# A change to a kernel

A Trainium2 kernel in raw Bass. Each change is traced through the code before it is run; then its result is given, and at the end why.

## The inputs

From the reference program:

~~~python
D_MODEL = 1024
BATCH = 1
SEQ = 256
DEPTH = 2
F32 = jnp.float32
RMS_EPS = 1e-6
NEG = -1e30
N_ATTN_HEADS = 8
ATTN_HEAD_DIM = 64
ATTN_WIDTH = N_ATTN_HEADS * ATTN_HEAD_DIM
REL_BUCKETS = 32
REL_MAX_DIST = 1024
SSD_HEADS = 24
SSD_HEAD_DIM = 64
SSD_INNER = SSD_HEADS * SSD_HEAD_DIM
SSD_GROUPS = 4
SSD_STATE = 128
SSD_CONV = 4
SSD_CHUNK = 128
SSD_XBC = SSD_INNER + 2 * SSD_GROUPS * SSD_STATE
SWA_KV_HEADS = 2
SWA_WINDOW = 128
SWA_BLOCK = 128
GDN_HEADS = 12
GDN_HEAD_DIM = 128
GDN_INNER = GDN_HEADS * GDN_HEAD_DIM
GDN_CONV = 4
GDN_CHUNK = 64
MOBA_BLOCK = 256
MOBA_TOPK = 3
MOBA_QBLOCK = 128
FFN_DIM = 2816
FFN_CONV = 3
MIX_WIDTH = SSD_INNER + ATTN_WIDTH
AB_SIZES = (SSD_INNER, SSD_XBC, SSD_HEADS, ATTN_WIDTH, SWA_KV_HEADS * ATTN_HEAD_DIM, SWA_KV_HEADS * ATTN_HEAD_DIM)
AB_COLS = sum(AB_SIZES)
AB_SPLITS = tuple(int(v) for v in np.cumsum(AB_SIZES)[:-1])
CD_COLS = sum(CD_SIZES)
CD_SPLITS = tuple(int(v) for v in np.cumsum(CD_SIZES)[:-1])
~~~

The reference program's inputs, by name, type and shape:

~~~text
x: float32 [1, 256, 1024]
c: float32 [1, 1024]
rel_bias: float32 [32, 8]
norm_w: float32 [2, 4, 1024]
ada_w: float32 [2, 1024, 6144]
ada_b: float32 [2, 6144]
ab_w_in: float32 [1, 1024, 4888]
ab_w_out: float32 [1, 2048, 1024]
ssd_conv_w: float32 [1, 4, 2560]
ssd_conv_b: float32 [1, 2560]
ssd_dt_bias: float32 [1, 24]
ssd_a_log: float32 [1, 24]
ssd_d: float32 [1, 24]
ssd_norm_w: float32 [1, 1536]
swa_sinks: float32 [1, 8]
cd_w_in: float32 [1, 1024, 7704]
cd_w_out: float32 [1, 2048, 1024]
gdn_conv_w: float32 [1, 4, 4608]
gdn_dt_bias: float32 [1, 12]
gdn_a_log: float32 [1, 12]
gdn_norm_w: float32 [1, 128]
ffn_w_up: float32 [2, 1024, 5632]
ffn_conv_w: float32 [2, 3, 5632]
ffn_conv_b: float32 [2, 5632]
ffn_w_down: float32 [2, 2816, 1024]
~~~

## The kernel

This version passes the check below. Parts that the changes do not touch are left out, as marked.

~~~python
from contextlib import ExitStack
import numpy as np
import concourse.bass as bass
from concourse import mybir
F32 = mybir.dt.float32
F32R = mybir.dt.float32r
ACT = mybir.ActivationFunctionType
ALU = mybir.AluOpType
AX = mybir.AxisListType
ds = bass.ds
P = 128
D_MODEL, SEQ = 1024, 256
DT = D_MODEL // P
NB = SEQ // P
# ... lines 15 to 17 left out
GH, GD, GC = 12, 128, 64
# ... lines 19 to 21 left out
XBC_T, ZT, GQ_T, MIX_T = 20, 12, 36, 16
def layout():
    parts, n = {}, 0
    for name, count in (("dt0", 1), ("conv0", XBC_T), ("q0", 4), ("k0", 1), ("v0", 1), ("z0", ZT), ("out0", MIX_T),
                        ("up0", 2 * FT), ("down0", FT), ("dt1", 1), ("conv1", GQ_T), ("q1", 4), ("k1", 4), ("v1", 4),
                        ("z1", ZT), ("out1", MIX_T), ("up1", 2 * FT), ("down1", FT)):
# ... lines 28 to 30 left out
PARTS, UNITS = layout()
# ... lines 32 to 37 left out
for _name, _rows in (("c", 8), ("ada_b", 96), ("norm", 64), ("conv0_w", 80), ("conv0_b", 20), ("ssd_norm", 12),
                     ("conv1_w", 144), ("gdn_norm", 1), ("up_w", 264), ("up_b", 88)):
    PRM[_name] = PRM_COLS
    PRM_COLS += _rows
PRM_G = -(-PRM_COLS // P)
ROW = {"dt_bias0": 0, "a_log0": 24, "d": 48, "sinks": 72, "dt_bias1": 80, "a_log1": 92}
# ... lines 44 to 50 stand in the diff
    CST_COLS += _n
def constants():
    c = np.zeros((P, CST_COLS), np.float32)
# ... lines 54 to 59 stand in the diff
    put("same_chunk", p // GC == f // GC)
    put("reverse", p + f == P - 1)
    put("keep", np.where(f >= p, -NEG, NEG))
    s, t = p % GC, np.arange(GC)[None, :]
    put("keep_chunk", np.where(t >= s, -NEG, NEG))
    for lv in range(LEVELS):
        b = 1 << lv
        m = (s // (2 * b) == t // (2 * b)) & (s // b % 2 == 0) & (t // b % 2 == 1)
        c[:, CST["level"] + lv * GC:CST["level"] + (lv + 1) * GC] = m
    put("ident_chunk", s == t)
    put("pick", np.broadcast_to(np.arange(255) == 127, (P, 255)))
    put("eps", np.full((P, 1), EPS_COL))
    return c
def bucket_rows():
    starts = [0, 1, 2, 3, 4, 5, 6, 7, 8, 9, 10, 11, 12, 13, 14, 15, 16, 21, 27, 35, 46, 59, 77, 99, 128, 166, 216]
    r = np.zeros((33, 2, 384), np.float32)
# ... lines 76 to 83 left out
def build(nc, w_dram, ada_dram, x_dram, prm_dram, row_dram, cst_dram, bucket_dram, rel_dram, scratch, out_dram):
    with ExitStack() as ctx:
        sem = lambda name: ctx.enter_context(nc.semaphore(name))
        cursor = [-(-nc.sbuf_base // 32) * 32]
        def sb(name, shape, dt=F32, at=None):
            size = int(np.prod(shape[1:])) * 4
            off = cursor[0] if at is None else at
            t = nc.alloc_sbuf_tensor_at(name, [P] + list(shape[1:]), dt, offset=off)
            if at is None:
                cursor[0] += -(-size // 32) * 32
            return t
# ... lines 95 to 98 left out
        KB = 1024
        x = sb("x", [P, NB, D_MODEL])
        h_hi = sb("h_hi", [P, DT, SEQ], F32R)
        h_lo = sb("h_lo", [P, DT, SEQ], F32R)
        raw = sb("raw", [P, 4, 8, P])
        w_hi = sb("w_hi", [P, 4, 4, P], F32R)
        w_lo = sb("w_lo", [P, 4, 4, P], F32R)
        cst = sb("cst", [P, CST_COLS])
        prm = sb("prm", [P, PRM_G * P])
        rows = sb("rows", [P, ROW_COLS])
# ... lines 109 to 115 stand in the diff
        arena = region(78 * KB)
        extra = region(12 * KB)
        ada_rows = sb("ada_rows", [P, 2, P], at=extra)
        ada_first = sb("ada_first", [P, 4, 8, P], at=arena + 62 * KB)
        ada_ssd = sb("ada_ssd", [P, 4, 8, P], at=at_hi)
        ada_long = sb("ada_long", [P, 8, 8, P], at=arena + 30 * KB)
        ada_out1 = sb("ada_out1", [P, 6, 8, P], at=arena + 12 * KB)
        ada_sum = sb("ada_sum", [P, 2, 2, P], at=extra + 10 * KB)
        assert cursor[0] <= nc.sbuf_usable_end, (cursor[0], nc.sbuf_usable_end)
        conv0 = sb("conv0", [P, XBC_T, SEQ], at=arena)
        conv1 = sb("conv1", [P, GQ_T, SEQ], at=arena)
        convs = (conv0, conv1)
        zs = sb("zs", [P, ZT, SEQ], at=arena + 36 * KB)
        y_junk = sb("y_junk", [P, NB, 2, 512], at=arena)
        x_junk = sb("x_junk", [P, NB, D_MODEL], at=arena)
        yr = sb("yr", [P, DT, SEQ], at=arena)
        yn = sb("yn", [P, NB, 2, 512], at=arena + 8 * KB)
        diag = sb("diag", [P, NB, P], at=arena + 22 * KB)
# ... lines 134 to 143 left out
        scores = sb("scores", [P, AH, 384], at=at_hi)
        probs_t = sb("probs_t", [P, 2, 384], at=at_hi + 12 * KB)
        att_q = sb("att_q", [P, 4, SEQ], at=at_lo)
        att_k = sb("att_k", [P, 4, SEQ], at=at_lo + 4 * KB)
        att_v = sb("att_v", [P, NB, 512], at=at_lo + 8 * KB)
        bias = sb("bias", [P, AH, SEQ], at=arena + 48 * KB)
        hankels = (sb("hankel0", [P, AH, SEQ], at=arena + 20 * KB), sb("hankel1", [P, AH, SEQ], at=at_hi))
        xs_tok = sb("xs_tok", [P, NB, 1536], at=arena + 20 * KB)
        b_tok = sb("b_tok", [P, SSD_G, P], at=arena + 32 * KB)
        cb = sb("cb", [P, NB, SSD_G, P], at=arena + 48 * KB)
# ... lines 154 to 163 left out
        NS = NB * GH
        v_tok = sb("v_tok", [P, NB, GH, GD], at=arena + 48 * KB)
        k_tok = sb("k_tok", [P, NB, GH, GD], at=arena + 24 * KB)
        attn_t = sb("attn_t", [P, NS, GC], at=arena + 60 * KB)
        state = sb("state", [P, GH, GD], at=arena + 72 * KB)
        dec = sb("dec", [P, NS, GC], at=at_hi)
        sys_t = sb("sys_t", [P, NS, GC], at=at_hi + 6 * KB)
        inv = sb("inv", [P, NS, GC], at=at_hi + 12 * KB)
        step_y = sb("step_y", [P, NS, GC], at=at_hi)
        inv_t = sb("inv_t", [P, NS, GC], at=at_lo + 12 * KB)
        inv_t_bd = sb("inv_t_bd", [P, NS, P], at=at_lo)
        off_bd = sb("off_bd", [P, NS, P], at=arena + 66 * KB)
        egc = sb("egc", [P, NS, P], at=extra)
        step_y_bd = sb("step_y_bd", [P, NS, P], at=extra)
        g_sq = sb("g_sq", [P, 3, 2, SEQ], at=extra)
        resid = sb("resid", [P, 2, 2, 4, GD], at=at_hi)
        v_new = sb("v_new", [P, 2, 3, 4, GD], at=at_lo)
        o_tok = sb("o_tok", [P, NB, GH, GD], at=arena + 48 * KB)
        o_sq = sb("o_sq", [P, NB, GH, GD], at=extra)
        o_t = sb("o_t", [P, 3, 4, P], at=arena)
        PB = [ctx.enter_context(nc.psum_tensor(f"proj{i}", [P, 512], F32)) for i in range(4)]
        AB = [ctx.enter_context(nc.psum_tensor(f"acc{i}", [P, 512], F32)) for i in range(4)]
        BANKS = PB + AB
        ada_ps = AB[3]
        def C(name, a=0, n=None, p0=0, p1=P):
            n = n or 128
            return cst[p0:p1, CST[name] + a:CST[name] + a + n]
        EPS = cst[:, CST["eps"]:CST["eps"] + 1]
        acc = lambda k: AB[k // 2][:, (k % 2) * SEQ:(k % 2 + 1) * SEQ]
        y_bank = lambda a, b: AB[2 * b + a]
# ... lines 194 to 211 left out
        copied = sem("copied")
# ... lines 213 to 233 left out
        c_ks_mm, c_resid, c_tr_mm, c_vnew, c_o_mm, c_o, c_u_mm, c_state = (
            sem(n) for n in ("scan_ks_mm", "scan_resid", "scan_tr_mm", "scan_vnew", "scan_o_mm", "scan_o", "scan_u_mm", "scan_state"))
        o_sqd, o_root, o_scaled, o_turned, o_mixed, o_rounded = (
            sem(n) for n in ("o_sqd", "o_root", "o_scaled", "o_turned", "o_mixed", "o_rounded"))
# ... lines 238 to 240 left out
        for name, (n0, cnt) in PARTS.items():
            key = {"dt": (dt_read, 1), "conv": (conv_taps, 3), "up": (up_taps, 2)}.get(name[:-1], (copied, 1))
# ... lines 243 to 248 left out
        def bank_id(n):
            name = next(q for q, (n0, cnt) in PARTS.items() if n0 <= n < n0 + cnt)
            if name == "z1":
                return 6
            return n % 4 if name[:-1] in ("dt", "conv", "up") else n % 2
        banks = {n: BANKS[bank_id(n)] for n in freed}
        before = {n: max((m for m in freed if m < n and bank_id(m) == bank_id(n)), default=None) for n in freed}
# ... lines 256 to 273 left out
            size = ADA_RINGS[units_]
            ring = ada_long if size == 8 else ada_out1 if size == 6 else ada_ssd if units_[0] == 28 else ada_first
            return ring[:, m % size:m % size + count], size
        quad_rows = lambda i: (PB[2 - i % 2] if i < 4 else PB[3])[:, P * (i % 2 + 1):P * (i % 2 + 2)]
        ada_pair = lambda m: ADA_SUMMED.index(m) // 2
# ... lines 279 to 285 stand in the diff
        def bc(ap, *shape):
            return ap.broadcast_to(list(shape))
        def one(ap):
            return ap.rearrange("p (a t) -> p a t", a=1)
        last_copy = {q: freed[PARTS[q][0] + PARTS[q][1] - 1][1] for q in ("k0", "v0", "z0", "k1", "v1", "z1")}
        O_BANK = (AB[3], PB[2])
        Y_BANK = (AB[2], AB[3], PB[2])
        POSTS = ("out0", "down0", "out1", "down1")
        G_BANKS = ((PB[0], PB[1]), (PB[1], PB[3]), (PB[0], PB[3]), (PB[1], PB[3]))
        G_ROWS = (g_low, g_low, g_high, g_low)
        ADA_BANK = {"down0": PB[0], "q1": PB[3], "k1": PB[3],
                    "v1": PB[3], "out1": PB[1], "down1": PB[2]}
# ... lines 298 to 303 left out
            ADA_AFTER["down0", k] = 52 + k - 3
        def k_tail(name, k):
            if name == "out1":
                return not 2 <= k < 14
            count = {"down0": 20}.get(name, 4)
# ... lines 309 to 314 stand in the diff
        def _(sp):
            def load_w(n, i=0):
                if n >= 4:
                    sp.wait_ge(w_split, 8 * i + 2 * n - 6)
                sp.dma_start(raw[:, n % 4].rearrange("p (o a) b -> p o (a b)", o=1),
# ... lines 320 to 397 left out
            sp.wait_ge(c_o, 12)
# ... lines 399 to 410 left out
            for q, (b, c) in enumerate(((0, slice(0, D_MODEL)), (1, slice(0, 512)), (1, slice(512, D_MODEL)))):
# ... lines 412 to 415 left out
        def _(pe):
            def mm(out, a, b, start=True, stop=True):
                return pe.matmul(out, a, b, start=start, stop=stop, skip_group_check=True)
# ... lines 419 to 428 left out
            def ada_turn(i):
                pe.wait_ge(ada_copied, i + 1)
                mm(PB[3][:, 4 * i:4 * i + 4], ada_rows[:, i % 2], cst[:, CST["ident"]:CST["ident"] + P:32]).then_inc(ada_added, 4)
# ... lines 432 to 459 left out
            def turn_dt(layer):
                bank = banks[PARTS[f"dt{layer}"][0]]
# ... lines 462 to 563 left out
            def attention(layer):
# ... lines 565 to 569 left out
                pe.wait_ge(copied, last_copy[f"k{layer}"])
                for h in range(AH):
# ... lines 572 to 576 left out
                    mm(AB[h % 3][:, SEQ:SEQ + P], q_[:, 0:P], k_[:, 0:P]).then_inc(s_scored, 1)
# ... lines 578 to 598 left out
                pe.wait_ge(copied, last_copy[f"v{layer}"])
                def values(h):
                    p0, t = AD * (h % 2), h // 2
                    c0 = AD * (h if layer else h // 4)
                    o, pt = O_BANK[t % 2][p0:p0 + AD], probs_t[:, h % 2]
                    pe.wait_ge(s_copied, n8 + h + 1)
                    if t >= 2:
                        pe.wait_ge(s_ready, 4 * layer + t - 1)
                    mm(o[:, 0:P], att_v[:, 0, c0:c0 + AD], pt[:, 2 * P:3 * P])
                    mm(o[:, P:2 * P], att_v[:, 0, c0:c0 + AD], pt[:, 0:P], True, False)
                    mm(o[:, P:2 * P], att_v[:, 1, c0:c0 + AD], pt[:, P:2 * P], False, True).then_inc(s_out, 1)
# ... lines 610 to 633 left out
            def ssd():
# ... lines 635 to 639 left out
                for m in range(7):
                    bank = item(m)
# ... lines 642 to 647 left out
                for b in range(NB):
                    bank = item(7 + b)
# ... lines 650 to 656 left out
                mm(PB[2][:, 48:72], C("ones"), S("da", 0, 24)).then_inc(d_cum_mm, 1)
# ... lines 658 to 683 left out
                def group_sums(g):
                    pe.wait_ge(d_sq, g + 1)
                    for k in range(3):
                        for q in range(4):
                            last = mm(PB[2][32 * q:32 * q + 32, 64 * g:64 * g + 64], C("ones", 0, 32), y_sq[:, g, k, 64 * q:64 * q + 64],
# ... lines 689 to 697 left out
                for half in range(2):
                    for q in range(4):
                        out = PB[half][:, :].rearrange("p (g t) -> p g t", g=2)[:, :, 64 * q:64 * q + 64]
                        last = mm(out, bc(C("ident", 32 * q, 1), P, P), group_inv[:, P * half:P * half + P].rearrange("p (g t) -> p g t", g=2))
                    last.then_inc(d_spread, 1)
                accumulate(0, (3,))
            def stacks(out, a, b, m):
                for q in range(8):
                    for j in range(2):
                        last = mm(out[j * GC:j * GC + GC, q * GC:q * GC + GC], a(8 * m + q)[:, j * GC:j * GC + GC], b(8 * m + q))
                return last
            def lengths(n):
                pe.wait_ge(n_sq, n + 1)
                for q in range(2):
                    last = column_sums(PB[2], g_sq[:, n % 3, q], 4 * n + 2 * q, n == 0 and q == 0, n == 11 and q == 1)
                last.then_inc(n_sum, 1)
            def unit_lengths():
                pe.wait_ge(n_inv, 1)
                pe.wait_ge(bias_ready, 2)
                for n in range(12):
                    if n >= 4:
                        pe.wait_ge(n_unit, n - 3)
                    for q in range(2):
                        last = spread_rows(AB[n % 4][:, q * SEQ:q * SEQ + SEQ], S("l2_inv", 4 * n + 2 * q, 2))
                    last.then_inc(n_spread, 1)
                pe.wait_ge(gate_ready, 2)
                either = [bc(C("same_chunk", j * GC, 1), P, P) for j in range(2)]
                for q, summed in enumerate([C("triu_chunk"), C("same_chunk")] + either):
                    last = mm(PB[2][:, 24 * q:24 * q + 24], summed, S("da", 0, 24))
                last.then_inc(g_cum_mm, 1)
                pe.wait_ge(n_unit, 12)
            def gdn():
                pe.wait_ge(g_cum, 1)
                for n in range(6):
                    if n >= 2:
                        pe.wait_ge(g_decay, n - 1)
                    for q in range(4):
                        last = mm(PB[n % 2][:, q * P:q * P + P], bc(S("da", 4 * n + q, 1), P, P), C("triu_chunk"))
                    last.then_inc(g_decay_mm, 1)
                pe.wait_ge(n_unit, 12)
                for n in range(6):
                    if n >= 4:
                        pe.wait_ge(k_copied, n - 3)
                    for q in range(4):
                        b, h = (4 * n + q) // GH, (4 * n + q) % GH
                        last = pe.transpose(AB[n % 4][:, q * P:q * P + P], conv1[:, 12 + h, b * P:b * P + P], C("ident"))
                    last.then_inc(k_turned, 1)
                pe.wait_ge(k_copied, 6)
                for m in range(3):
                    for w, rhs in ((0, 12), (1, 0)):
                        bank = 2 * m + w
                        if bank >= 4:
                            pe.wait_ge(g_gram, bank - 3)
                        for q in range(8):
                            b, h = (8 * m + q) // GH, (8 * m + q) % GH
                            for j in range(2):
                                t = slice(b * P + j * GC, b * P + j * GC + GC)
                                last = mm(AB[bank % 4][j * GC:j * GC + GC, q * GC:q * GC + GC], conv1[:, 12 + h, t],
                                          conv1[:, rhs + h, t])
                        last.then_inc(g_gram_mm, 1)
                of, iv, it = (lambda s: off_bd[:, s]), (lambda s: inv[:, s]), (lambda s: inv_t[:, s])
                it_bd, sy, sy_bd = (lambda s: inv_t_bd[:, s]), (lambda s: step_y[:, s]), (lambda s: step_y_bd[:, s])
                pe.wait_ge(g_decay, 6)
                for lv in range(LEVELS):
                    for m in range(3):
# ... lines 763 to 765 left out
                        stacks(BANKS[m], of, iv if lv else (lambda s: C("ident_chunk", 0, GC)), m).then_inc(i_y_mm, 1)
# ... lines 767 to 769 left out
                    for m in range(3):
                        at = 3 * (lv - 1) + m + 1
                        if at <= ZT:
                            project("z1", some=(at - 1,))
                        if lv < LEVELS - 1:
                            pe.wait_ge(i_y, at)
                            pe.wait_ge(i_bd, at)
                            stacks(BANKS[3 + m], it_bd, sy, m).then_inc(i_z_mm, 1)
                        pe.wait_ge(i_y_bd, at)
# ... lines 779 to 833 stand in the diff
                        accumulate(2, (n // 2,))
                    pe.wait_ge(o_scaled, n + 1)
# ... lines 836 to 842 stand in the diff
            pe.wait_ge(in_landed[1], 16)
            for g in range(PRM_G):
                last = pe.transpose(PB[g // 4][:, (g % 4) * P:(g % 4 + 1) * P], prm_rows[:, g, :], C("ident"))
            last.then_inc(prm_turned, 1)
            pe.wait_ge(c_ready, 1)
# ... lines 848 to 856 left out
            for v in range(2):
                last = mm(PB[2 * v][0:AH, 0:384], rel[0:33, :], bucket[0:33, v, :])
# ... lines 859 to 881 left out
            project("conv1")
# ... lines 883 to 904 left out
        def _(act):
# ... lines 906 to 982 left out
            def copy_unit(fn, dst):
                return lambda k, i, j, ps: act.activation(dst(k), ps, fn).then_inc(copied, 1)
# ... lines 985 to 1008 left out
            def mean_squares(norm):
                for b in range(NB):
# ... lines 1011 to 1015 left out
                    act.activation(x_junk[:, b, 0:w], x[:, b, 0:w], ACT.Square, scale=D_MODEL ** -0.5, accum_out=M("x_ms", b, 1)).then_inc(x_sq, 1)
# ... lines 1017 to 1043 left out
            def attention(layer):
# ... lines 1045 to 1059 left out
                else:
                    stream("v1", some=(2, 3))
                    act.wait_ge(w_used, 2 * (PARTS["v1"][0] + 4))
                    for b in range(NB):
                        act.activation(att_v[:, b], V_BANK[b][:, :], ACT.Copy).then_inc(copied, 2)
                    for m in range(6):
                        act.wait_ge(v_turned, m + 1)
                        b, h = 4 * m // GH, 4 * m % GH
                        act.activation(v_tok[:, b, h:h + 4].rearrange("p a b -> p (a b)"), AB[m % 4][:, :], ACT.Copy).then_inc(v_copied, 1)
                for h in range(AH):
# ... lines 1070 to 1072 left out
                    act.activation(probs_t[:, h % 2], AB[h % 3][:, 0:384], ACT.Copy).then_inc(s_copied, 1)
# ... lines 1074 to 1079 left out
            def gates(layer):
                n = 48 if layer == 0 else 24
                heads = (SSD_H, GH)[layer]
# ... lines 1083 to 1088 left out
            def copy_z(k, i, j, ps):
                act.activation(zs[:, k], ps, ACT.Copy).then_inc(copied, 1)
            def z_to_silu(k, i, j, ps):
                act.activation(zs[:, k], ps, ACT.Silu).then_inc(copied, 1)
            def silu_z():
                act.wait_ge(copied, last_copy["z0"])
                for g in range(4):
                    act.activation(zs[:, 3 * g:3 * g + 3], zs[:, 3 * g:3 * g + 3], ACT.Silu).then_inc(z_silu, 1)
            def ssd():
                flat = lambda ap: ap.rearrange("p a b -> p (a b)")
                def item(m, dst, width=512):
                    act.wait_ge(d_item_mm, m + 1)
                    act.activation(dst, AB[m % 4][:, 0:width], ACT.Copy).then_inc(d_item, 1)
# ... lines 1102 to 1106 left out
                for b in range(NB):
# ... lines 1108 to 1113 left out
                for n in range(12):
                    act.wait_ge(d_diff, n + 1)
                    if n >= 6:
                        act.wait_ge(d_y_mm, n - 1)
                        act.activation(flat(cexp[:, n % 2]), AB[n % 2][:, :], ACT.Exp)
# ... lines 1119 to 1124 left out
                for g in range(SSD_G):
                    act.wait_ge(d_gated, g + 1)
                    act.activation(y_sq[:, g], y_ssd[:, 3 * g:3 * g + 3], ACT.Square).then_inc(d_sq, 1)
# ... lines 1128 to 1131 left out
                act.activation(group_rms[:, :], PB[2][:, 0:256], ACT.Sqrt, bias=EPS, scale=1.0 / 384).then_inc(d_root, 1)
# ... lines 1133 to 1136 left out
            def square(n):
                if n >= 3:
                    act.wait_ge(n_sum, n - 2)
                act.activation(g_sq[:, n % 3], conv1[:, 2 * n:2 * n + 2], ACT.Square).then_inc(n_sq, 1)
# ... lines 1141 to 1146 left out
            def gdn():
                flat = lambda ap: ap.rearrange("p a b -> p (a b)")
                for n in range(6):
                    act.wait_ge(g_diff, n + 1)
                    act.activation(flat(egc[:, 4 * n:4 * n + 4]), PB[n % 2][:, :], ACT.Exp)
                    d_ = flat(dec[:, 4 * n:4 * n + 4])
                    act.activation(d_, d_, ACT.Exp).then_inc(g_decay, 1)
                halves = (slice(0, GC), slice(GC, P))
                def transposed_bd(at, m):
                    act.wait_ge(i_inv, at)
                    for r in halves:
                        last = act.activation(inv_t_bd[r, 8 * m:8 * m + 8, r], inv_t[r, 8 * m:8 * m + 8], ACT.Copy)
# ... lines 1159 to 1162 left out
                for lv in range(1, LEVELS):
                    for m in range(3):
                        s8 = slice(8 * m, 8 * m + 8)
                        act.wait_ge(i_y_mm, 3 * lv + m + 1)
                        if lv < LEVELS - 1:
                            act.activation(flat(step_y[:, s8]), BANKS[m][:, :], ACT.Copy).then_inc(i_y, 1)
                        if lv == 1 and m == 0:
                            act.wait_ge(zeroed, 3)
                        for r in halves:
                            last = act.activation(step_y_bd[r, s8, r], BANKS[m][r, :].rearrange("p (a d) -> p a d", a=8), ACT.Copy)
                        last.then_inc(i_y_bd, 1)
                        if 3 * (lv - 1) + m < ZT:
                            stream("z1", z_to_silu, some=(3 * (lv - 1) + m,))
                    if lv < LEVELS - 2:
# ... lines 1177 to 1188 stand in the diff
                stream("out1", some=(0,))
                for n, (g, b) in enumerate(OUT_STEPS):
                    if n == 3:
                        stream("out1", some=(1,))
                    act.wait_ge(o_mixed, n + 1)
                    act.activation(a_hi[:, 4 * g:4 * g + 4, b * P:b * P + P], o_t[:, n % 3], ACT.Copy).then_inc(o_rounded, 1)
            def key0(k, i, j, ps):
# ... lines 1196 to 1198 left out
                last.then_inc(copied, 1)
            def values(k, i, j, ps):
                act.activation(v_rows[:, :], ps, ACT.Copy).then_inc(v0_copied, 1)
            def turned_values():
                act.wait_ge(v0_turned, 1)
                act.activation(att_v[:, :, 0:P], banks[PARTS["v0"][0]][:, SEQ:2 * SEQ].rearrange("p (b c) -> p b c", b=NB),
                               ACT.Copy).then_inc(copied, 1)
            def mixer(layer):
                stream(f"dt{layer}", lambda k, i, j, ps: act.activation(dt_rows[:, :], ps, ACT.Copy).then_inc(dt_copied, 1))
                conv(layer)
                for q in range(4):
# ... lines 1210 to 1213 left out
                    last = act.activation(bias[:, 2 * q:2 * q + 2].rearrange("p a b -> p (a b)"), AB[q][:, :], ACT.Copy)
                last.then_inc(bias_ready, 1)
                query = lambda k, i, j, ps: act.activation(att_q[:, j], ps, ACT.Copy, scale=AD ** -0.5).then_inc(copied, 1)
# ... lines 1217 to 1219 left out
                else:
# ... lines 1221 to 1224 left out
                    for k in range(8):
# ... lines 1226 to 1232 left out
                        if k == 6:
                            act.wait_ge(n_sum, 12)
                            act.activation(S("l2", 0, 48), PB[2][:, 0:48], ACT.Sqrt, bias=EPS).then_inc(n_root, 1)
                    lengths()
                if layer == 0:
                    stream("v0", values)
# ... lines 1239 to 1263 left out
        def _(dve):
# ... lines 1265 to 1277 left out
            def ada_term(m, k, i=0):
                p = ada_pair(m)
                dst, w, c_ = ada_sum[:, p % 2], ada_slots(m, 2)[0][:, :, k], c_cols[:, k:k + 1]
                if k == 0:
# ... lines 1282 to 1285 left out
                    dve.tensor_scalar(dst, w, c_, None, ALU.mult).then_inc(ada_terms, 1)
                else:
                    dve.wait_ge(ada_terms, 8 * p + k + 16 * i)
                    dve.scalar_tensor_tensor(dst, w, c_, dst, ALU.mult, ALU.add).then_inc(ada_terms, 1)
# ... lines 1290 to 1370 left out
            def read_mods(a, b, bank):
                dve.wait_ge(ada_added, b)
                m = mods[:, :, :, :].rearrange("p l s k -> p (l s k)")
                dve.tensor_tensor(m[:, a:b], bank[:, a:b], prm[:, PRM["ada_b"] + a:PRM["ada_b"] + b], ALU.add).then_inc(mods_read, 1)
# ... lines 1375 to 1422 left out
            def unit_x(norm, b):
                dve.wait_ge(x_root, 2 * norm + b + 1)
                link(dve.reciprocal(M("x_inv", b, 1), M("x_rms", b, 1)))
                dve.tensor_scalar(diag[:, b], C("ident"), M("x_inv", b, 1), None, ALU.mult).then_inc(x_diag, 1)
# ... lines 1427 to 1501 left out
            def ssd():
# ... lines 1503 to 1509 left out
                dve.tensor_tensor(S("tail", 0, 24), PB[2][:, 48:72], S("cum", 0, 24), ALU.subtract).then_inc(d_cum, 1)
# ... lines 1511 to 1575 left out
            def lengths():
                gates(1)
                for n in range(12):
                    dve.wait_ge(n_spread, n + 1)
                    t = conv1[:, 2 * n:2 * n + 2]
                    dve.tensor_tensor(t, t, AB[n % 4][:, :].rearrange("p (a t) -> p a t", a=2), ALU.mult).then_inc(n_unit, 1)
# ... lines 1582 to 1585 left out
                dve.tensor_tensor(S("tail", 0, 24), PB[2][:, 24:48], S("cum", 0, 24), ALU.subtract).then_inc(g_cum, 1)
            def gdn():
                stack = lambda ap, n: bc(ap.rearrange("p (s d) -> p s d", d=1), ap.shape[0], ap.shape[1], n)
                keep = bc(C("keep_chunk", 0, GC).rearrange("p (a d) -> p a d", a=1), P, 4, GC)
                for n in range(6):
                    dve.wait_ge(g_decay_mm, n + 1)
                    ps = PB[n % 2][:, :].rearrange("p (a d) -> p a d", a=4)
                    for j in range(2):
                        r = slice(j * GC, j * GC + GC)
                        last = dve.tensor_tensor(dec[r, 4 * n:4 * n + 4], ps[r, :, r], stack(S("cum", 4 * n, 4, r.start, r.stop), GC), ALU.subtract)
# ... lines 1596 to 1598 left out
                for n in range(6):
                    dve.wait_ge(k_turned, n + 1)
                    b, h = 4 * n // GH, 4 * n % GH
                    dve.tensor_tensor(k_tok[:, b, h:h + 4], AB[n % 4][:, :].rearrange("p (a d) -> p a d", a=4),
                                      stack(S("tail", 4 * n, 4), GD), ALU.mult).then_inc(k_copied, 1)
                ident = bc(C("ident_chunk", 0, GC).rearrange("p (a d) -> p a d", a=1), P, 8, GC)
                three = lambda bank: bank[:, :].rearrange("p (a d) -> p a d", a=8)
                def off_blocks(lv, m):
                    s8 = slice(8 * m, 8 * m + 8)
                    for r in (slice(0, GC), slice(GC, P)):
                        mask = bc(C("level", lv * GC, GC, r.start, r.stop).rearrange("p (a d) -> p a d", a=1), GC, 8, GC)
                        last = dve.tensor_tensor(off_bd[r, s8, r], sys_t[r, s8], mask, ALU.mult)
                    last.then_inc(i_off, 1)
                for m in range(3):
                    s8 = slice(8 * m, 8 * m + 8)
                    dve.wait_ge(g_gram_mm, 2 * m + 1)
                    dve.wait_ge(g_decay, min(6, 2 * m + 2))
                    link(dve.tensor_tensor(sys_t[:, s8], three(AB[2 * m % 4]), dec[:, s8], ALU.mult))
                    link(dve.tensor_tensor(sys_t[:, s8], sys_t[:, s8], stack(S("beta", 8 * m, 8), GC), ALU.mult))
                    dve.sem_inc(g_gram, 1)
                    dve.wait_ge(g_gram_mm, 2 * m + 2)
                    dve.tensor_tensor(attn_t[:, s8], three(AB[(2 * m + 1) % 4]), dec[:, s8], ALU.mult).then_inc(g_gram, 1)
# ... lines 1621 to 1623 left out
                    mask = bc(C("level", 0, GC).rearrange("p (a d) -> p a d", a=1), P, 8, GC)
                    link(dve.tensor_tensor(inv_t[:, s8], sys_t[:, s8], mask, ALU.mult))
                    dve.tensor_tensor(inv_t[:, s8], ident, inv_t[:, s8], ALU.subtract)
                dve.wait_ge(g_gram_mm, 6)
                for b in range(NB):
                    t = conv1[:, 12:12 + GH, b * P:b * P + P]
                    dve.tensor_tensor(t, t, egc[:, b * GH:b * GH + GH], ALU.mult).then_inc(g_scaled, 1)
                for lv in range(LEVELS):
                    if lv == 0:
                        for m in range(3):
                            s8 = slice(8 * m, 8 * m + 8)
                            dve.wait_ge(i_y_mm, m + 1)
                            dve.tensor_tensor(inv[:, s8], ident, three(BANKS[m]), ALU.subtract).then_inc(i_inv, 1)
# ... lines 1637 to 1640 left out
                    if lv:
                        for m in range(3):
                            s8 = slice(8 * m, 8 * m + 8)
                            dve.wait_ge(i_inv, 3 * (lv - 1) + m + 1)
                            if lv < LEVELS - 1:
                                dve.wait_ge(i_z_mm, 3 * (lv - 1) + m + 1)
                                dve.tensor_tensor(inv[:, s8], inv[:, s8], three(BANKS[3 + m]), ALU.subtract)
                            dve.wait_ge(i_zt_mm, 3 * (lv - 1) + m + 1)
                            dve.tensor_tensor(inv_t[:, s8], inv_t[:, s8], three(BANKS[m]), ALU.subtract).then_inc(i_inv, 1)
                            if 3 * (lv - 1) + m < ZT:
                                stream("z1", some=(3 * (lv - 1) + m,))
                def residual(n):
                    c, g = SCAN[n]
                    b, r = c // 2, slice((c % 2) * GC, (c % 2) * GC + GC)
                    if c == 0:
                        if n >= 2:
                            dve.wait_ge(c_tr_mm, n - 1)
                        dve.tensor_copy(resid[r, 0, n % 2], v_tok[r, b, 4 * g:4 * g + 4]).then_inc(c_resid, 1)
                    else:
                        dve.wait_ge(c_ks_mm, n - 2)
                        dve.tensor_tensor(resid[r, c % 2, n % 2], v_tok[r, b, 4 * g:4 * g + 4],
                                          BANKS[0][r, :].rearrange("p (a d) -> p a d", a=4), ALU.subtract).then_inc(c_resid, 1)
                def values(n):
                    c, g = SCAN[n]
                    b, r = c // 2, slice((c % 2) * GC, (c % 2) * GC + GC)
                    dve.wait_ge(c_tr_mm, n + 1)
                    dve.tensor_tensor(v_new[r, c % 2, g], BANKS[2 + n % 2][r, :].rearrange("p (a d) -> p a d", a=4),
                                      stack(S("beta", b * GH + 4 * g, 4, r.start, r.stop), GD), ALU.mult).then_inc(c_vnew, 1)
                def states(n):
                    c, g = SCAN[n]
                    if c == 3:
                        return
                    b, j = c // 2, c % 2
                    dve.wait_ge(c_u_mm, n + 1)
                    if c == 0:
                        dve.tensor_copy(state[:, 4 * g:4 * g + 4], BANKS[6 + n % 2][:, :].rearrange("p (a d) -> p a d", a=4)).then_inc(c_state, 1)
                        return
                    for q in range(4):
                        h = 4 * g + q
                        last = dve.scalar_tensor_tensor(state[:, h], state[:, h], S(f"tot{j}", b * GH + h, 1),
                                                        BANKS[6 + n % 2][:, q * GD:q * GD + GD], ALU.mult, ALU.add)
                    last.then_inc(c_state, 1)
# ... lines 1683 to 1692 stand in the diff
                    g, b = OUT_STEPS[n]
                    dve.wait_ge(o_rounded, n + 1)
                    t = slice(b * P, b * P + P)
                    dve.tensor_tensor(a_lo[:, 4 * g:4 * g + 4, t], o_t[:, n % 3], a_hi[:, 4 * g:4 * g + 4, t].bitcast(F32),
                                      ALU.subtract).then_inc(o_split, 1)
                    if b:
                        dve.wait_ge(o_split, n + 1)
                        dve.sem_inc(mix_ready, 4)
                def scale(n):
                    g, b = OUT_STEPS[n]
                    o = o_tok[:, b, 4 * g:4 * g + 4]
                    dve.tensor_tensor(o, o, stack(S("o_inv", b * GH + 4 * g, 4), GD), ALU.mult).then_inc(o_scaled, 1)
                dve.wait_ge(o_root, 1)
                link(dve.reciprocal(S("o_inv", 0, 24), S("o_rms", 0, 24)))
                dve.wait_ge(c_o, 12)
                dve.wait_ge(copied, last_copy["z1"])
# ... lines 1709 to 1711 left out
                for n, (g, b) in enumerate(OUT_STEPS):
# ... lines 1713 to 1719 left out
                    dve.scalar_tensor_tensor(o_t[:, n % 3], PB[1 + n % 3][:, :].rearrange("p (a t) -> p a t", a=4),
# ... lines 1721 to 1725 left out
            def mixer(layer):
# ... lines 1727 to 1730 left out
                if layer:
# ... lines 1732 to 1734 left out
                    dve.tensor_scalar(S("l2_inv", 0, 24), S("l2_inv", 0, 24), GD ** -0.5, None, ALU.mult).then_inc(n_inv, 1)
# ... lines 1736 to 1738 left out
                if layer == 0:
# ... lines 1740 to 1742 left out
                    read_mods(16, 52, PB[3])
                    for which_ in range(1, 4):
                        make_gain(0, which_, 2)
                else:
                    lengths()
                    attention(1)
                    read_mods(72, 80, PB[3])
# ... lines 1750 to 1753 left out
            dve.tensor_copy(prm[:, 0:512], PB[0][:, :])
            dve.tensor_copy(prm[:, 512:PRM_G * P], PB[1][:, 0:PRM_G * P - 512]).then_inc(prm_ready, 1)
# ... lines 1756 to 1759 left out
            for v in range(2):
                last = dve.tensor_copy(bias_vec[0:AH, v], PB[2 * v][0:AH, 0:384])
            last.then_inc(vec_copied, 1)
            read_mods(0, 16, PB[3])
# ... lines 1764 to 1783 left out
        def _(pool):
# ... lines 1785 to 1789 left out
            for b in range(NB):
                t = conv1[:, 0:GH, b * P:b * P + P]
                pool.tensor_tensor(t, t, egc[:, b * GH:b * GH + GH], ALU.mult).then_inc(g_scaled, 1)
# ... lines 1793 to 1796 left out
            pool.memset(v_new[:, :, :, :, :], 0.0).then_inc(zeroed, 1)
            pool.memset(resid[:, :, :, :, :], 0.0).then_inc(zeroed, 1)
# ... lines 1799 to 1844 left out
~~~

## The check

Each version is built for the chip and then run in the instruction-level simulator with its race detector on. The run must end, and the outputs must be finite and agree with the reference within bounds. A version can fail by a data race, a semaphore race, a deadlock, NaN or inf, wrong values, a read of memory that it has not written, or a refusal by the build. The simulator fills memory that was never written with NaN and refuses most reads of bytes that still belong to an earlier tile.

## Change 1, to the kernel above

~~~diff
--- before.py
+++ after.py
@@ -44,7 +44,7 @@
 ROW_COLS = 104
 LEVELS = 6
 CST, CST_COLS = {}, 0
-for _name, _n in (("ident", 128), ("ones", 128), ("triu", 128), ("triu_chunk", 128), ("same_chunk", 128),
+for _name, _n in (("ident", 128), ("ident_wrap", 64), ("ones", 128), ("triu", 128), ("triu_chunk", 128), ("same_chunk", 128),
                   ("reverse", 128), ("keep", 128), ("keep_chunk", 64), ("level", LEVELS * 64),
                   ("ident_chunk", 64), ("pick", 255), ("eps", 1)):
     CST[_name] = CST_COLS
@@ -54,6 +54,7 @@
     p, f = np.arange(P)[:, None], np.arange(P)[None, :]
     put = lambda name, v: c.__setitem__((slice(None), slice(CST[name], CST[name] + v.shape[1])), v)
     put("ident", np.eye(P))
+    put("ident_wrap", np.eye(P)[:, :64])
     put("ones", np.ones((P, P)))
     put("triu", p <= f)
     put("triu_chunk", (p <= f) & (p // GC == f // GC))
@@ -109,7 +110,7 @@
         mods = sb("mods", [P, 2, 6, DT])
         gain = sb("gain", [P, 2, 4, DT])
         c_cols = sb("c_cols", [P, DT])
-        small = sb("small", [P, 36, 48])
+        small = sb("small", [P, 34, 48])
         at_hi, at_lo = region(22 * KB), region(22 * KB)
         a_hi = sb("a_hi", [P, 22, SEQ], F32R, at=at_hi)
         a_lo = sb("a_lo", [P, 22, SEQ], F32R, at=at_lo)
@@ -279,7 +280,7 @@
         names = {}
         def S(name, a=0, n=48, p0=0, p1=P):
             names.setdefault(name, len(names))
-            assert len(names) <= 36
+            assert len(names) <= 34
             return small[p0:p1, names[name], a:a + n]
         NORM_AT = {"y_ms": 0, "y_part": 4, "y_rms": 6, "y_inv": 8, "x_ms": 10, "x_rms": 12, "x_inv": 14, "root_table": 16, "x_part": 17}
         M = lambda name, a, n: S("norm", NORM_AT[name] + a, n)
@@ -309,6 +310,8 @@
             return k >= count if isinstance(k, int) else count <= 4
         V_BANK = (PB[0], PB[1])
         OUT_STEPS = [(g, b) for g in range(GH // 4) for b in range(NB)]
+        SCAN_O = (PB[1], AB[0], AB[1])
+        row_half = lambda c: slice(c % 2 * GC, c % 2 * GC + GC)
         SCAN = [(c, g) for c in range(SEQ // GC) for g in range(GH // 4)]
         block = ctx.enter_context(nc.Block())
         @block.sync
@@ -779,55 +782,57 @@
                         stacks(BANKS[m], sy_bd, it, m).then_inc(i_zt_mm, 1)
                 pe.wait_ge(i_inv, 3 * LEVELS)
                 pe.wait_ge(g_scaled, 4)
-                def ks(n):
+                def states(n):
                     c, g = SCAN[n]
                     if not c:
                         return
                     pe.wait_ge(c_state, 3 * (c - 1) + g + 1)
                     if n >= 4:
                         pe.wait_ge(c_resid, n)
+                    if n >= 6:
+                        pe.wait_ge(c_o, n - 5)
                     for q in range(4):
                         h = 4 * g + q
-                        last = mm(BANKS[0][(c % 2) * GC:(c % 2) * GC + GC, q * GD:q * GD + GD],
-                                  conv1[:, 12 + h, c * GC:c * GC + GC], state[:, h])
+                        last = mm(BANKS[0][row_half(c), q * GD:q * GD + GD], conv1[:, 12 + h, c * GC:c * GC + GC], state[:, h])
+                        mm(SCAN_O[n % 3][row_half(c + 1), q * GD:q * GD + GD], conv1[:, h, c * GC:c * GC + GC], state[:, h], True, False)
                     last.then_inc(c_ks_mm, 1)
-                def tr(n):
+                def update(n):
                     c, g = SCAN[n]
-                    b, r = c // 2, slice((c % 2) * GC, (c % 2) * GC + GC)
-                    pe.wait_ge(c_resid, n + 1)
-                    if n >= 2:
-                        pe.wait_ge(c_vnew, n - 1)
-                    for q in range(4):
-                        h = 4 * g + q
-                        last = mm(BANKS[2 + n % 2][r, q * GD:q * GD + GD], inv_t[:, b * GH + h], resid[:, c % 2, n % 2, q])
-                    last.then_inc(c_tr_mm, 1)
-                def ou(n):
-                    c, g = SCAN[n]
-                    b, r = c // 2, slice((c % 2) * GC, (c % 2) * GC + GC)
                     pe.wait_ge(c_vnew, n + 1)
-                    if n >= 2:
-                        pe.wait_ge(c_o, n - 1)
-                    for q in range(4):
-                        h = 4 * g + q
-                        o = BANKS[4 + n % 2][r, q * GD:q * GD + GD]
-                        if c:
-                            mm(o, conv1[:, h, c * GC:c * GC + GC], state[:, h], True, False)
-                        last = mm(o, attn_t[:, b * GH + h], v_new[:, c % 2, g, q], not c, True)
-                    last.then_inc(c_o_mm, 1)
                     if c == 3:
                         return
                     if n >= 2:
                         pe.wait_ge(c_state, n - 1)
                     for q in range(4):
-                        last = mm(BANKS[6 + n % 2][:, q * GD:q * GD + GD], k_tok[:, b, 4 * g + q], v_new[:, c % 2, g, q])
+                        last = mm(BANKS[6 + n % 2][:, q * GD:q * GD + GD], k_tok[:, c // 2, 4 * g + q], v_new[:, c % 2, g, q])
                     last.then_inc(c_u_mm, 1)
+                def solve_and_read(n, m):
+                    if n < len(SCAN):
+                        c, g = SCAN[n]
+                        pe.wait_ge(c_resid, n + 1)
+                        if n >= 2:
+                            pe.wait_ge(c_vnew, n - 1)
+                    for q in range(4):
+                        if n < len(SCAN):
+                            h = 4 * g + q
+                            last = mm(BANKS[2 + n % 2][row_half(c), q * GD:q * GD + GD], inv_t[:, c // 2 * GH + h], resid[:, c % 2, n % 2, q])
+                            if q == 3:
+                                last.then_inc(c_tr_mm, 1)
+                        if m >= 0:
+                            c_, g_ = SCAN[m]
+                            h = 4 * g_ + q
+                            last = mm(SCAN_O[m % 3][row_half(c_ + 1), q * GD:q * GD + GD], attn_t[:, c_ // 2 * GH + h],
+                                      v_new[:, c_ % 2, g_, q], not c_, True)
+                            if q == 3:
+                                last.then_inc(c_o_mm, 1)
+                pe.wait_ge(copied, last_copy["z1"])
                 for n in range(len(SCAN) + 2):
                     if n < len(SCAN):
-                        ks(n)
-                    if 0 <= n - 1 < len(SCAN):
-                        tr(n - 1)
+                        states(n)
                     if n >= 2:
-                        ou(n - 2)
+                        update(n - 2)
+                    if n >= 1:
+                        solve_and_read(n - 1, n - 2)
                 pe.wait_ge(c_o, 12)
                 for n, (g, b) in enumerate(OUT_STEPS):
                     if n % 2 == 0:
@@ -836,7 +841,7 @@
                     if n >= 3:
                         pe.wait_ge(o_mixed, n - 2)
                     for q in range(4):
-                        last = pe.transpose(PB[1 + n % 3][:, q * P:q * P + P], o_tok[:, b, 4 * g + q], C("ident"))
+                        last = mm(PB[1 + n % 3][:, q * P:q * P + P], o_tok[:, b, 4 * g + q], C("ident", GC, P))
                     last.then_inc(o_turned, 1)
                 accumulate(2, (3,))
             pe.wait_ge(in_landed[0], 16)
@@ -1177,12 +1182,12 @@
                         for m in range(3):
                             transposed_bd(3 * lv + m + 1, m)
                 for n, (c, g) in enumerate(SCAN):
-                    b, r = c // 2, slice((c % 2) * GC, (c % 2) * GC + GC)
+                    b, r, bank = c // 2, row_half(c + 1), SCAN_O[n % 3]
                     act.wait_ge(c_o_mm, n + 1)
                     for q in range(4):
-                        act.activation(o_sq[r, b, 4 * g + q], BANKS[4 + n % 2][r, q * GD:q * GD + GD], ACT.Square,
+                        act.activation(o_sq[r, b, 4 * g + q], bank[r, q * GD:q * GD + GD], ACT.Square,
                                        accum_out=S("o_rms", b * GH + 4 * g + q, 1, r.start, r.stop)).then_inc(o_sqd, 1)
-                    act.activation(o_tok[r, b, 4 * g:4 * g + 4], BANKS[4 + n % 2][r, :].rearrange("p (a d) -> p a d", a=4),
+                    act.activation(o_tok[r, b, 4 * g:4 * g + 4], bank[r, :].rearrange("p (a d) -> p a d", a=4),
                                    ACT.Copy).then_inc(c_o, 1)
                 act.wait_ge(o_sqd, 48)
                 act.activation(S("o_rms", 0, 24), S("o_rms", 0, 24), ACT.Sqrt, bias=EPS, scale=1.0 / GD).then_inc(o_root, 1)
@@ -1683,10 +1688,10 @@
                 dve.wait_ge(g_tot, 2)
                 dve.wait_ge(zeroed, 5)
                 for n in range(len(SCAN) + 2):
+                    if n >= 2:
+                        values(n - 2)
                     if n < len(SCAN):
                         residual(n)
-                    if 0 <= n - 1 < len(SCAN):
-                        values(n - 1)
                     if n >= 2:
                         states(n - 2)
                 def o_rest(n):
~~~

### Trace

1. Hunks in order.
 - The constant table gains `("ident_wrap", 64)` after `ident`.
 - `put("ident_wrap", ...)` fills it.
 - `small` goes from 36 to 34 slots, and so does the assert.
 - `SCAN_O = (PB[1], AB[0], AB[1])` and `row_half` are added.
 - PE: `ks`/`tr`/`ou` become `states`/`update`/`solve_and_read`. The state term of the output moves early into `SCAN_O`, on the opposite row half. Semaphores touched are c_state, c_resid, c_o, c_ks_mm, c_vnew, c_u_mm, c_tr_mm, c_o_mm and copied.
 - PE: the output transpose becomes a matmul with `C("ident", GC, P)`.
 - ACT: `o_sq`, `o_rms` and `o_tok` are written on rows `row_half(c + 1)`.
 - DVE: `values(n - 2)` now comes before `residual(n)`.

2. Space and constants. `cst` grows by 64*4 = 256 bytes. `small` shrinks by 2*48*4 = 384 bytes, and 34*192 = 6528 is a multiple of 32. The layout is no larger than before. Whether all S names fit in 34 depends on omitted lines, so the assert cannot be settled from here.

3. Does the wrapped identity undo the swap? `C("ident", 64, 128)` reads identity columns 64..127 and then the 64 columns of `ident_wrap`, so rhs[k, j] = 1 where k = (j + 64) % 128. The product gives out[d, j] = o_tok[(j + 64) % 128, d]. Chunk 0 sits on rows 64..127 and lands in columns 0..63, so the tokens come back in order. `o_rms` and `o_inv` share the swapped rows with `o_tok`, and `scale` works row by row. The permutation itself is consistent. Both operands are fp32 in SBUF and the output is 128 columns of one bank, which is legal.

4. Does the new pipeline hang?
 - Trip 0: DVE does residual(0).
 - Trip 1: PE solve(0) needs c_resid 1. DVE does residual(1).
 - Trip 2: DVE values(0) needs c_tr_mm 1 and residual(2) needs c_tr_mm 1. PE update(0) needs c_vnew 1, then solve(1) needs c_resid 2.
 - Trip 3: PE states(3) needs c_state 1, given by DVE states(0) in trip 2 after c_u_mm 1.
 - Trip 6: PE states(6) needs c_state 4 (DVE trip 5, from update(3) in PE trip 5), c_resid 6 (DVE trip 5) and c_o 1 (ACT step 0).
 - Trip 13: update(11) waits c_vnew 12 and returns. solve_and_read(12, 11) skips the solve and raises c_o_mm to 12.
 No cycle appears.

5. Banks. At n = 3 PE writes PB[1] rows 0..63 while ACT may still read step 0 from PB[1] rows 64..127. The Trainium skill's PSUM page says different quadrants of one bank may be accessed together, so this alone is no collision on the chip. At n = 6 rows 64..127 are reused, and `pe.wait_ge(c_o, n - 5)` gives c_o >= 1, which covers step 0's reads. At n = 11 the wait is c_o >= 6, which covers step 5. The wait on `last_copy["z1"]` clears the z1 bank (BANKS[6]) before the first update.

6. Are the four q groups in one SCAN_O bank safe while open? For n = 3, `states` issues `mm(SCAN_O[0][0:64, q*128:...], ..., state[:, h], True, False)` for q = 0, 1, 2, 3. All four carry start in the same bank and quadrants 0 and 1. The attention terms follow in trip 5 with `not c_` = False. By the PSUM page, each first_mm clears the written bits of the whole 2 KiB bank on its quadrants. After q = 3 only columns 384..511 keep theirs. The later matmuls for q = 0, 1 and 2 therefore overwrite the state term, and only q = 3 adds. The removed code started and finished each q back to back, so its later clears did no harm. For c >= 1, three heads in four lose the state contribution. This gives finite, wrong numbers, and applies to nine of the twelve steps.

7. Which bytes does the swapped ACT write hit? `v_tok` is at `arena + 48 * KB` with shape [P, NB, GH, GD]. `o_tok` is at `arena + 48 * KB` with the same shape, so the two are the same memory. Previously chunk c's output replaced chunk c's own v rows, after `residual` had consumed them. Now ACT step 0 (c = 0, g = 0) has r = row_half(1) = 64..127, b = 0, and writes `o_tok[64:128, 0, 0:4]`. DVE residual(3) (c = 1, g = 0) reads `v_tok[64:128, 0, 0:4]`. These bytes are identical.

8. Is that pair ordered in either direction?
 - The ACT write waits only for `c_o_mm >= 1`, raised by PE solve_and_read(1, 0) in trip 2.
 - DVE residual(3) waits `c_ks_mm >= 1`, raised by PE states(3) in trip 3. That comes after c_o_mm 1 in PE program order, so the read cannot be forced before the write.
 - In the other direction, residual(3) would need a chain from c_o >= 1. states(3) waits only c_state 1, because the c_resid wait starts at n = 4 and the c_o wait at n = 6. DVE trip 3 waits c_tr_mm 2 and c_ks_mm 1, and neither follows ACT's c_o.
 The write and the read are unordered on ACT and DVE. An order would not help either: the write first destroys chunk 1's v before it is used.

9. The same question for other steps. Steps 1 and 2 hit residual(4) and residual(5) through groups 1 and 2. residual(4) follows states(4), which waits only c_state and c_resid. Chunk 1 writes rows 0..63 of block 0, whose v was read by residuals 0..2, so that direction is harmless. Chunk 2 step 6 writes rows 64..127 of block 1, which residual(9) reads. states(9) waits c_o >= 4, not 7, so it has the same fault. `o_sq` lies in `extra` over egc and step_y_bd, whose readers finished before the scan through g_scaled 4 and i_inv 18.

10. The DVE reorder. `values(n - 2)` writes v_new[r, c % 2, g], last used by chunk c - 2. For n = 6 values waits c_tr_mm 7, and PE solve(6) runs in trip 7, after solve_and_read(m = 0) in trip 2. PE matmuls complete in order, so v_new is free. The resid slot n % 2 on half c % 2 at n = 5 was last read by solve(3) in trip 4. residual(5) waits c_ks_mm 3, raised in trip 5 behind it. Both close.

11. Weighing. Two faults stand. The o_tok/v_tok overlap is an unordered ACT write against a DVE read in the first trips of the scan, present on every schedule because no semaphore chain joins them. The cleared written bits give wrong values that only the final comparison would show. The race detector should meet the overlap first. The forecast is a data race on the shared bytes at arena + 48 KB, with wrong values behind it.

Verdict before the run: it fails with a data race (chance of passing: 3 in 100).

### Result

The version failed with a data race.

~~~text
RaceCondition: Single-core race (core 0)
READ(v_tok_110) without proper synchronization with prior op WRITE(o_tok_126) which is Activation instruction #917, but this READ is only synchronized with Activation instructions through #912.
Prior Instruction I-8539 : ACT Activation out=[dt.float32@o_tok_126_set+196608:[[3072, 64], [1, 512]]] in=[dt.float32@proj1_set+32768:[[512, 64], [1, 512]], 0, 1, 0] func=ActivationFunctionType.Copy  update:S[scan_o]++1
Current Instruction I-11363 : DVE TensorTensor wait:S[scan_ks_mm]>=1 out=[dt.float32@resid_124_set+132608:[[2048, 64], [1, 512]]] in=[dt.float32@v_tok_110_set+196608:[[3072, 64], [1, 512]], dt.float32@proj0_set+32768:[[512, 64], [1, 512]]] op=AluOpType.subtract  update:S[scan_resid]++1
~~~

## Trying a fix

Steps 7 and 8 found it: READ v_tok_110, waiting only scan_ks_mm>=1, is residual(3); WRITE o_tok_126, raising scan_o, is ACT step 0. Even chunks' copies must follow residual(n + 3) through c_resid, which also mends step 9's case. Step 6's repeated clears need one start per bank.

~~~diff
--- before.py
+++ after.py
@@ -795,5 +795,5 @@
                         h = 4 * g + q
                         last = mm(BANKS[0][row_half(c), q * GD:q * GD + GD], conv1[:, 12 + h, c * GC:c * GC + GC], state[:, h])
-                        mm(SCAN_O[n % 3][row_half(c + 1), q * GD:q * GD + GD], conv1[:, h, c * GC:c * GC + GC], state[:, h], True, False)
+                        mm(SCAN_O[n % 3][row_half(c + 1), q * GD:q * GD + GD], conv1[:, h, c * GC:c * GC + GC], state[:, h], q == 0, False)
                     last.then_inc(c_ks_mm, 1)
                 def update(n):
@@ -1188,4 +1188,6 @@
                         act.activation(o_sq[r, b, 4 * g + q], bank[r, q * GD:q * GD + GD], ACT.Square,
                                        accum_out=S("o_rms", b * GH + 4 * g + q, 1, r.start, r.stop)).then_inc(o_sqd, 1)
+                    if c % 2 == 0:
+                        act.wait_ge(c_resid, n + 4)
                     act.activation(o_tok[r, b, 4 * g:4 * g + 4], bank[r, :].rearrange("p (a d) -> p a d", a=4),
                                    ACT.Copy).then_inc(c_o, 1)
~~~

The copy of step n now follows residual(n + 3). That residual needs states(n + 3), which waits c_o >= n - 2 at most, so no cycle forms; n = 8 asks for the final count of 12. One start clears the two quadrants, the other heads overwrite, and all four attention terms then add. The risk left is PE and ACT sharing a SCAN_O bank on opposite halves, or an unseen dependence in left-out lines. A pass is likely. Chance of passing: 84 in 100.

The patched version passed the check.

The run confirms that both hunks together pass; neither was tested alone, and the patched version was not run on a chip. The patch cures the race: each even chunk's copy now follows the last read of the partner chunk's v rows. It keeps the swap and the early state term, and gives up only the freedom to copy before `residual(n + 3)`. The `q == 0` start mends a fault that the first run had not reached.

## Why change 1 failed

The rule for the race is in the code: two buffers may share bytes only if, for each shared byte, the last read of the old contents is ordered before the first write of the new. Before the change each chunk's output went to its own v rows, whose residual came earlier in the chain to `c_o_mm`.

A chip could be harmed by the race, because two engines used the same live bytes with nothing between them; the Trainium skill's architecture page calls unsynced concurrent access a real hazard.

The second fault goes by its PSUM page: one start clears the bank's written bits on the quadrants written, so groups left open there can share only the first start. The removed code finished each head's group before the next one's start.

The trace in hindsight. The forecast of a data race was right, and steps 7 and 8 decided it. Step 8's "An order would not help either" is false: `c_resid >= n + 4` before the copies of even chunks puts the read first, and the patched version passed. For the same reason its "the read cannot be forced before the write" holds only for the waits then in the code. Step 6's fault holds by the PSUM rule and the code, but the first run stopped before showing it, and no run tested its mend alone. Step 9's further pair, `residual(9)` against step 6 with `c_o` only 4, recounts correctly, though no message names it; the new wait of 10 covers it. Step 2 left the 34-name assert open on omitted lines; the build reaching simulation settles it.

To carry over. When a change moves a result to other rows of a buffer that shares bytes with an input, check which chunk's input lives in those rows and whether its last read is ordered before the write. When it also keeps several accumulation groups open in one PSUM bank and quadrant, count their start flags.
